# A change to a kernel

A Trainium2 kernel in raw Bass. Each change is traced through the code before it is run; then its result is given, and at the end why.

## The inputs

From the reference program:

~~~python
D_MODEL = 2048
BATCH = 1
SEQ = 512
DEPTH = 2
DEC_BATCH = 8
DEC_SEQ = 4
PAST_LEN = 1024
PAGE_SIZE = 128
N_A_LAYERS = DEPTH // 2
N_B_LAYERS = DEPTH - N_A_LAYERS
D_RNN = (D_MODEL * 5) // 4
LRU_BLOCK = 256
N_LRU_BLOCKS = D_RNN // LRU_BLOCK
CONV_W = 4
LRU_C = 8.0
HEAD_DIM = 128
N_HEADS = D_MODEL // HEAD_DIM
KV_HEADS = 4
GROUP = N_HEADS // KV_HEADS
ATT_WIDTH = N_HEADS * HEAD_DIM
KV_WIDTH = KV_HEADS * HEAD_DIM
Q_BLOCK = 128
LOGIT_BIAS_INIT = -8.0
EPS = 1e-6
kernel_name = "yoco_rglru_stickbreaking_step"
~~~

The reference program's inputs, by name, type and shape:

~~~text
x_prompt: float32 [1, 512, 2048]
x_sample: float32 [8, 4, 2048]
cache_k: float32 [80, 128, 4, 128]
cache_v: float32 [80, 128, 4, 128]
state_conv: float32 [8, 1, 3, 2560]
state_h: float32 [8, 1, 2560]
page_table: int32 [8, 8]
g_pre: float32 [2, 2048]
g_post: float32 [2, 2048]
a_w_in: float32 [1, 2048, 5120]
a_conv_w: float32 [1, 4, 2560]
a_conv_b: float32 [1, 2560]
a_w_r: float32 [1, 10, 256, 256]
a_b_r: float32 [1, 2560]
a_w_i: float32 [1, 10, 256, 256]
a_b_i: float32 [1, 2560]
a_lambda: float32 [1, 2560]
a_w_out: float32 [1, 2560, 2048]
kv_norm: float32 [2048]
w_k: float32 [2048, 512]
w_v: float32 [2048, 512]
b_w_in: float32 [1, 2048, 4096]
b_logit: float32 [1, 16]
b_w_out: float32 [1, 2048, 2048]
~~~

## The kernel

This version passes the check below. Parts that the changes do not touch are left out, as marked.

~~~python
from contextlib import ExitStack
import concourse.bass as bass
from concourse import mybir
F32 = mybir.dt.float32
F32R = mybir.dt.float32r
BF16 = mybir.dt.bfloat16
I32 = mybir.dt.int32
ALU = mybir.AluOpType
ACT = mybir.ActivationFunctionType
P = 128
D = 2048
KD = D // P
# ... lines 13 to 16 left out
HALF = TOK // 2
# ... lines 18 to 32 left out
UT = 8
# ... lines 34 to 37 left out
G_PRE0, G_PRE1, G_POST0, G_POST1, G_KV = range(5)
# ... lines 39 to 45 left out
B_FULL, B_SPLIT = KD - 6, 6
# ... lines 47 to 52 left out
E_FULL, E_SPLIT = KD - 6, 6
EH0 = E0 + 2 * E_FULL
H_UNITS = 4 * E_SPLIT
UNITS = EH0 + H_UNITS
# ... lines 57 to 59 left out
SQ3 = B_FULL + 2 * B_SPLIT
SE0 = SD0 + 2 * NKV + 2 * NH
SH0 = SE0 + E_FULL
RESIDUAL_AT = [2 * E_SPLIT + 2 + o * 9 // KD for o in range(KD)]
# ... lines 64 to 66 left out
LAST_PAIRS = E_FULL // 2 - 1
# ... lines 68 to 86 left out
    def done(self, ins):
        ins.then_inc(self.sem, 1)
        self.local += 1
        self.eng.wait_ge(self.sem, self.origin + self.local)
# ... lines 91 to 96 left out
def build(nc, a, out):
    ctx = ExitStack()
    with ctx:
        def sem(name):
            return ctx.enter_context(nc.semaphore(name))
        base = (nc.sbuf_base + 31) // 32 * 32 if isinstance(nc.sbuf_base, int) else 0
        at = [base]
        def sb(name, shape, dt=F32, offset=None):
            size = 2 if dt is BF16 else 4
            for n in shape[1:]:
                size *= n
            if offset is None:
                offset = at[0]
                at[0] += (size + 31) // 32 * 32
# ... lines 111 to 117 stand in the diff
        T, T_AT = sb("T", [P, 12, 572])
        RS, _ = sb("RS", [P, TOK])
        CH, CH_AT = sb("CH", [P, KR, CROWS])
        C8, _ = sb("C8", [P, 2, KR])
        SM, _ = sb("SM", [P, 8, KR])
        GN, _ = sb("GN", [P, KD, 5])
        SO, SO_AT = sb("SO", [P, KR, SCOLS])
        IDN, _ = sb("IDN", [P, P])
        ONE, _ = sb("ONE", [P, P])
        TRI, _ = sb("TRI", [P, 2, P], F32R)
        HIDE, _ = sb("HIDE", [P, 2 * P], BF16)
        IDR, _ = sb("IDR", [P, P], BF16)
        BIAS, _ = sb("BIAS", [P, NH])
        QS, QS_AT = sb("QS", [P, NH * NS + GRP * NT])
        KST, _ = sb("KST", [P, NKV, NS])
        VST, _ = sb("VST", [P, KVW])
        PT, _ = sb("PT", [1, NB * NPAGE], I32)
        KVP = [sb("KVP0", [P, 4, SEQ], F32R, offset=GWS_AT)[0], sb("KVP1", [P, 4, SEQ], F32R, offset=Y_AT + KD * TOK * 4)[0]]
        KPG = [sb("KPG0", [P, 4, KVW], offset=GWS_AT)[0], sb("KPG1", [P, 4, KVW], offset=U_AT + 2 * KD * TOK * 4)[0]]
        VPG, _ = sb("VPG", [P, 4, KVW], offset=U_AT + 2 * KD * TOK * 4 + 4 * KVW * 4)
        KPT, _ = sb("KPT", [P, 4, KVW], offset=Y_AT + KD * TOK * 4)
        WPT, _ = sb("WPT", [P, 2, SEQ], offset=GW_AT)
        RUN, _ = sb("RUN", [P, SEQ], offset=CH_AT)
        NEW, _ = sb("NEW", [P, KR * SCOLS], offset=SO_AT)
        YO, _ = sb("YO", [P, 3, D], offset=U_AT)
        YO0, _ = sb("YO0", [P, 2, D], offset=U_AT + 2 * KD * TOK * 4)
        RAW2, _ = sb("RAW2", [P, 2, UT, P], offset=GWS_AT)
        WS2, _ = sb("WS2", [P, 2, UT, P], F32R, offset=Y_AT + KD * TOK * 4)
        WS3, _ = sb("WS3", [P, 2, UT, P], F32R, offset=T_AT + 8 * 572 * 4)
        WSX, _ = sb("WSX", [P, 2, 2, UT, P], F32R, offset=U_AT + 32 * TOK * 4)
        NRM, _ = sb("NRM", [P, TOK], offset=U_AT + 32 * TOK * 4)
        XT, _ = sb("XT", [P, 3, 2, KQ, HALF], F32R, offset=Y_AT + 4 * TOK * 4)
        SUMS, _ = sb("SUMS", [P, 4, KQ, P], offset=Y_AT + 16 * TOK * 4)
        WSS, _ = sb("WSS", [P, 2, 2, KQ, P], F32R, offset=U_AT + 36 * TOK * 4)
        SNAP, _ = sb("SNAP", [P, 4, HALF], offset=QS_AT)
        XD0, _ = sb("XD0", [P, 2, KQ, HALF], offset=Y_AT + 16 * TOK * 4)
        XD1, _ = sb("XD1", [P, 2, KQ, HALF], offset=U_AT + 36 * TOK * 4)
# ... lines 155 to 160 stand in the diff
        DEPS, _ = sb("DEPS", [P, 1])
        SSQ, _ = sb("SSQ", [P, 4, 5])
        RT, _ = sb("RT", [P, 5, 5])
        xin, _ = sb("xin", [P, 5, D], offset=Y_AT)
        prow, _ = sb("prow", [CROWS, RNN], offset=GW_AT)
        grow, _ = sb("grow", [5, D], offset=U_AT + 20 * TOK * 4)
        srow, _ = sb("srow", [SCOLS, RNN], offset=GW_AT)
        PS = ctx.enter_context(nc.psum_tensor("PS", [P, 2, 2, 512], F32))
        Z = ctx.enter_context(nc.psum_tensor("Z", [P, 2, 2, 512], F32))
        xT = nc.dram_tensor("scratch_x", (KD, P, TOK), F32, kind="Internal").ap()
        x1T = nc.dram_tensor("scratch_x1", (KD, P, TOK), F32, kind="Internal").ap()
# ... lines 172 to 175 left out
        x_back = [sem(f"x_back{n}") for n in range(4)]
        x_back2 = [sem(f"x_back2{n}") for n in range(4)]
# ... lines 178 to 218 left out
        y_sum = sem("y_sum")
# ... lines 220 to 258 left out
        w_low = sem("w_low")
        unit_done = sem("unit_done")
        strip_out = sem("strip_out")
# ... lines 262 to 270 left out
        x_sq = sem("x_sq")
        sq_sum = sem("sq_sum")
# ... lines 273 to 328 left out
        def halves(ap):
            return ap.rearrange("p (a n) -> p a n", a=2)
        HALF_COLS = (0, P, HALF - P)
        def half(h):
            return slice(h * HALF, (h + 1) * HALF)
# ... lines 334 to 339 stand in the diff
        def b_tiles(v):
            return B_TILES[v % 3] if v < BH_UNITS else UT
        def pair(i, q):
            return 8 * i + 4 * q, 2 * (i - 1) + q
        def last_pair(e):
# ... lines 345 to 349 left out
        def c_bank(q, j, h):
            return (PS[:, 0] if j == 0 else (PS, Z)[q][:, 1])[:, h, 0:HALF]
        A_BANK = Z[:, 0, 0, 0:HALF]
        def gate_bank(n, i):
            return Z[:, n % 2] if i == 0 else (PS[:, 1], Z[:, 0], PS[:, 1], Z[:, 0] if i == NBLK - 1 else PS[:, 0])[n]
        def y_at(kt):
            return Y_GROUP[kt // 4] + kt % 4
        def half_raw(v):
            return (raw, RAW2)[v // 2 % 2][:, v % 2]
# ... lines 359 to 378 left out
        def _(sp):
# ... lines 380 to 387 left out
            def load_unit(m, slot, src, tiles=UT, reused=True):
                if reused:
                    sp.wait_ge(w_low, m - 1)
                sp.dma_start(raw[:, slot, 0:tiles, :], src).then_inc(unit_in[slot], 16)
# ... lines 392 to 432 left out
            sp.dma_start(BIAS[:], a["b_logit"].to_broadcast([P, NH])).then_inc(bias_in, 16)
# ... lines 434 to 449 left out
            def reload(h, o):
# ... lines 451 to 453 left out
                sp.dma_start(T[:, o % 4, half(h)], xT[o][:, half(h)]).then_inc((x_back, x_back2)[h][o % 4], 16)
# ... lines 455 to 466 left out
            def load_half_b(v):
                if v < 2:
                    sp.wait_ge(w_low, BH0 + v - 1)
                elif v < 4:
                    sp.wait_ge(state_out, 64)
                else:
                    sp.wait_ge(w_low, BH0 + v - 3)
# ... lines 474 to 490 left out
            for o in range(KD):
                sp.wait_ge(x1_sum[0], o + 1)
                sp.wait_ge(x1_sum[1], o + 1)
                sp.dma_start(x1T[o], Y[:, o, :]).then_inc(x1_kept, 16)
# ... lines 495 to 542 left out
            def load_last_pair(e):
                m, p, done = last_pair(e)
                for u in range(2):
                    for s in range(2):
                        if u:
                            sp.wait_ge(w_sum, s_base(p) + 4 - s)
                        col = (2 + 2 * e + s) * P
# ... lines 550 to 563 stand in the diff
                if v >= 4:
                    sp.wait_ge(w_low, EH0 + v - 3)
                elif v < 2:
                    sp.wait_ge(w_low, EH0 + v - 1)
                else:
                    sp.wait_ge(s_done, 3 * (PAIRS + LAST_PAIRS))
# ... lines 570 to 581 stand in the diff
                cols = slice(n * SEQ, (n + 1) * SEQ)
                sp.dma_start(y_p[0].rearrange("(t p) d -> p t d", p=P)[:, 2:4, cols], YO[:, 0:2, cols]).then_inc(stored, 16)
                sp.dma_start(y_s[:, cols], YO[0:NS, 2, cols]).then_inc(stored, 16)
            sp.wait_ge(stored, 128)
            sp.wait_ge(state_out, 64)
# ... lines 587 to 590 left out
        def _(pool):
# ... lines 592 to 611 left out
            def fold(of, m, slot, gain):
                pool.wait_ge(unit_in[slot], of * 8 + 16 * (m // 2 + 1 - RING2))
                g = GN[:, slot * UT:(slot + 1) * UT, gain:gain + 1].to_broadcast([P, UT, P])
                pool.tensor_tensor(raw[:, slot], raw[:, slot], g, ALU.mult).then_inc(w_fold, 1)
            def fold_first(n):
# ... lines 617 to 621 left out
                g = GN[:, n % 2 * UT:(n % 2 + 1) * UT, G_KV:G_KV + 1].to_broadcast([P, UT, P])
                pool.tensor_tensor(half_raw(v), half_raw(v), g, ALU.mult).then_inc(w_fold, 1)
            def add_square(n, par, norm_no, first):
                pool.wait_ge(x_sq, n + 1)
                sq = T[:, 4 + par, 0:TOK]
                if first:
                    if norm_no:
                        if norm_no == 1:
                            pool.wait_ge(ms_done, 1)
                        else:
                            pool.wait_ge(sq_sum, SQ3)
                    ins = pool.tensor_copy(T[:, 6, 0:TOK], sq)
                else:
                    pool.wait_ge(sq_sum, n)
                    ins = pool.tensor_tensor(T[:, 6, 0:TOK], T[:, 6, 0:TOK], sq, ALU.add)
# ... lines 637 to 654 left out
            def add_half_square(hs):
                cols = half(hs // B_SPLIT)
                pool.wait_ge(x_sq, B_FULL + hs + 1)
                pool.wait_ge(sq_sum, B_FULL + hs)
                pool.tensor_tensor(T[:, 6, cols], T[:, 6, cols], T[:, 4 + hs % 2, cols], ALU.add).then_inc(sq_sum, 1)
            for hs in range(2 * B_SPLIT - 2):
                if hs != B_SPLIT - 1:
                    add_half_square(hs)
# ... lines 663 to 692 left out
            for n in range(2):
                add_square(SQ3 + n, n, 3, n == 0)
            with pool.Fori(1, E_FULL // 2) as i:
                for n in range(2):
                    add_square(i * 2 + (SQ3 + n), n, 3, False)
# ... lines 698 to 701 left out
            for hs in range(2 * E_SPLIT):
                if hs % E_SPLIT == E_SPLIT - 1:
                    continue
                n = SQ3 + E_FULL + hs
                cols = half(hs // E_SPLIT)
                pool.wait_ge(x_sq, n + 1)
                pool.wait_ge(sq_sum, n)
                pool.tensor_tensor(T[:, 6, cols], T[:, 6, cols], T[:, 4 + hs % 2, cols], ALU.add).then_inc(sq_sum, 1)
# ... lines 710 to 712 left out
        def _(pe):
# ... lines 714 to 722 left out
            def unit(m, slot, s, tiles, hi_of, lo_of, first, last, wait_tile=None, at_tile=None):
                pe.wait_ge(w_low, m + 1)
# ... lines 725 to 731 left out
                ins.then_inc(unit_done, 1)
# ... lines 733 to 758 left out
            def first_tile(kt, strips=(0, 1)):
# ... lines 760 to 763 left out
                for s in strips:
                    if kt % UT == 0:
                        pe.wait_ge(w_low, 2 * (kt // UT) + s + 1)
                    ins = two_halves(PS[:, s], w[:, s, 0, kt % UT, :], w[:, s, 1, kt % UT, :], kt, KD + kt, kt == 0, kt == KD - 1)
                    if kt % UT == UT - 1:
                        ins.then_inc(unit_done, 1)
# ... lines 770 to 813 left out
            def two_strips(i, q):
                m, p = pair(i, q)
                pe.wait_ge(w_low, m + 1)
# ... lines 817 to 830 left out
                pe.wait_ge(w_low, m + 2)
# ... lines 832 to 835 left out
                pe.wait_ge(w_low, m + 3)
# ... lines 837 to 840 left out
                straight(0, q, 0, range(KQ, UT), False, False).then_inc(unit_done, 1)
                pe.wait_ge(s_low, DIFFS + 4 * p + 4)
                product(c_bank(q, 0, 1), s_of(0), x_of(KQ, 1), False, True, s_done)
                pe.wait_ge(w_low, m + 4)
                pe.wait_ge(p5_out, p + 1)
                straight(1, q, 1, range(UT), False, True).then_inc(unit_done, 1)
# ... lines 847 to 910 left out
            def half_unit_b(v):
                hs, o, h = b_strip(v)
                u = v % 3
                pe.wait_ge(w_low, BH0 + v + 1)
                if u == 0:
                    pe.wait_ge(strip_out, SBH0 + hs - 1)
# ... lines 917 to 921 left out
                ins.then_inc(unit_done, 1)
            def token_sums(z, h, last, squares):
                pe.matmul(z, ONE[:], T[:, 6, half(h)], start=True, stop=False, skip_group_check=True)
                pe.wait_ge(x_sq, squares)
# ... lines 926 to 950 left out
            pe.wait_ge(w_low, D0 + 1)
# ... lines 952 to 954 left out
            pe.wait_ge(w_low, D0 + 3)
            for kt in range(UT):
                first_head(0, kt, 1)
            for s in range(2):
                if s:
                    pe.wait_ge(w_low, D0 + 4)
# ... lines 961 to 965 left out
            for kt in range(KD):
                for s in range(2):
# ... lines 968 to 970 left out
                    if kt % UT == UT - 1:
                        ins.then_inc(unit_done, 1)
# ... lines 973 to 1178 left out
            def first_half(u, h, at_tile=None):
                pe.wait_ge(w_low, E0 + u + 1)
# ... lines 1181 to 1186 left out
                for c in range(UT):
# ... lines 1188 to 1191 left out
                    ins = three_pass(PS[:, 0, h, 0:HALF], WS[:, u, 0, c, :], WS[:, u, 1, c, :], U[:, x_hi(kt), cols],
                                     U[:, x_lo(kt), cols], kt == 0, kt == KD - 1)
                if h == 1:
                    ins.then_inc(unit_done, 1)
# ... lines 1196 to 1212 left out
            def last_strips(e):
                m, p, done = last_pair(e)
                q = e % 2
                pe.wait_ge(w_low, m + 1)
# ... lines 1217 to 1219 left out
                product(c_bank(q, 0, 0), w_of(0, KQ), x_of(KQ, 0), True, False, unit_done)
# ... lines 1221 to 1224 left out
                pe.wait_ge(w_low, m + 2)
                product(c_bank(q, 1, 0), w_of(1, KQ), xe_of(2), True, False, unit_done)
# ... lines 1227 to 1229 left out
                pe.wait_ge(w_low, m + 3)
# ... lines 1231 to 1234 left out
                straight(0, q, 0, range(KQ, UT), False, False).then_inc(unit_done, 1)
                pe.wait_ge(s_low, s_base(p) + 4)
                product(c_bank(q, 0, 1), e_of(0), x_of(KQ, 1), False, True, s_done)
                pe.wait_ge(w_low, m + 4)
                pe.wait_ge(p5_out, p + 1)
                straight(1, q, 1, range(UT), False, True).then_inc(unit_done, 1)
            for e in range(LAST_PAIRS):
                last_strips(e)
            def half_unit(v):
                hs, o, h = split_strip(v)
                u = v % 2
# ... lines 1246 to 1251 stand in the diff
                    ins = three_pass(PS[:, o % 2, h, 0:HALF], parts[:, 0, c, :], parts[:, 1, c, :],
                                     U[:, x_hi(kt), half(h)], U[:, x_lo(kt), half(h)], kt == 0, kt == KD - 1)
                ins.then_inc(unit_done, 1)
            def half_sums(h):
                if h == 1:
                    pe.wait_ge(y_sum, 1)
                pe.wait_ge(sq_sum, SQ3 + E_FULL + E_SPLIT * (h + 1) - 1)
# ... lines 1259 to 1265 stand in the diff
                    c = (2 * h + t) * P
                    ins = pe.transpose(Z[:, 1, o % 2, t * P:(t + 1) * P], Y[:, o, c:c + P], IDN[:])
                if h == 1:
                    ins = pe.transpose(Z[0:NS, 0, o % 2, 0:P], Y[:, o, SEQ:TOK], IDN[:])
                ins.then_inc(yt_done, 1)
            for v in range(H_UNITS):
                half_unit(v)
                if v == 2 * E_SPLIT:
# ... lines 1274 to 1278 left out
            for o in range(KD):
                if RESIDUAL_AT[o] + 2 >= H_UNITS:
# ... lines 1281 to 1284 left out
        def _(act):
            def high(m, slot, n, tiles=UT, done=None, folded=False):
                act.wait_ge(unit_done, m - 1 if done is None else done)
# ... lines 1288 to 1291 left out
                nc.scalar.activation(WS[:, slot, 0, 0:tiles, :], raw[:, slot, 0:tiles, :], ACT.Copy).then_inc(w_high, 1)
# ... lines 1293 to 1296 left out
            def root2():
                for h in range(2):
                    act.wait_ge(x1_squares[h], KD)
                seed(3, halves(RS[:]), Z[:, 0, :, 0:HALF])
# ... lines 1301 to 1304 left out
            def square_x(c, t):
# ... lines 1306 to 1309 left out
                nc.scalar.activation(T[0:rows, 4 + n % 2, 0:4 * P], xin[0:rows, t, c * 4 * P:(c + 1) * 4 * P], ACT.Square,
                                     accum_out=SSQ[0:rows, c, t:t + 1]).then_inc(ssq_done, 1)
            def x_split(f):
                act.wait_ge(x_out, f + 1)
                nc.scalar.activation(U[:, f, :], T[:, f % 4, 0:TOK], ACT.Copy,
                                     scale=GN[:, f, G_PRE0:G_PRE0 + 1]).then_inc(x_high, 1)
            def first_split(m):
                if m < 4:
                    act.wait_ge(unit_in[m % 2], 16 * (m // 2 + 1))
                    nc.scalar.activation((WS, WSX)[m // 2][:, m % 2, 0], raw[:, m % 2], ACT.Copy).then_inc(w_high, 1)
# ... lines 1320 to 1355 left out
            def chain_square(i):
                for j in range(2):
                    act.wait_ge(decay, i * 4 + 3 + j)
                    nc.scalar.activation(T[:, 10 + j, 0:TOK], T[:, 4 + j, 0:TOK], ACT.Square).then_inc(a_square, 1)
# ... lines 1360 to 1363 left out
            def sigmoid_gate(i, j):
                act.wait_ge(strip_out, i * 4 + (3 + j))
                nc.scalar.activation(T[:, j, SW:SW + TOK], Y[:, (2 * i + j) % 4, :], ACT.Sigmoid).then_inc(sg_ready, 1)
            def y_split(kt):
# ... lines 1368 to 1373 left out
                elif kt < 2 + KD:
                    act.wait_ge(unit_done, A_UNITS)
                else:
                    act.wait_ge(gates_done, 4 * NBLK)
                nc.scalar.activation(U[:, y_slot(kt, 0), :], Y[:, y_at(kt), :], ACT.Copy).then_inc(y_high, 1)
            def y_back(n):
                act.dma_start(Y[:, Y_GROUP[n]:Y_GROUP[n] + 4, :], yT[4 * n:4 * n + 4].rearrange("t p n -> p t n")).then_inc(into_y[n], 16)
            def y_store(i):
                act.wait_ge(y_done, 2 * i + 2)
                act.dma_start(yT[2 * i:2 * i + 2].rearrange("t p n -> p t n"), Y[:, 2 * i % 4:2 * i % 4 + 2, :]).then_inc(y_kept, 16)
# ... lines 1384 to 1386 left out
            def first_sum(m, p):
                act.wait_ge(unit_done, m)
                sum_high(p, 1, WS[:, 1, 0, 0:KQ, :])
            def second_half(m):
                act.wait_ge(unit_done, m)
                act.wait_ge(unit_in[1], loads(m))
                nc.scalar.activation(WS[:, 1, 0, KQ:UT, :], raw[:, 1, KQ:UT, :], ACT.Copy).then_inc(w_high, 1)
# ... lines 1394 to 1414 left out
            def x_scaled(kt):
                act.wait_ge(into_y[kt // 4], 48)
                nc.scalar.activation(XX[:, kt, :], XX[:, kt, :], ACT.Copy, scale=GN[:, kt, G_PRE0:G_PRE0 + 1]).then_inc(x_high, 1)
# ... lines 1418 to 1420 left out
            def keep(p, n):
                nc.scalar.activation(SNAP[:, n], A_BANK, ACT.Copy).then_inc(snap, 1)
# ... lines 1423 to 1438 left out
            def first_block():
# ... lines 1440 to 1450 left out
                act.wait_ge(unit_done, 7)
# ... lines 1452 to 1560 left out
            def square(n, par, src):
                if not isinstance(n, int) or n >= 2:
                    act.wait_ge(sq_sum, n - 1)
                nc.scalar.activation(T[:, 4 + par, 0:TOK], src, ACT.Square).then_inc(x_sq, 1)
            def pair_b(i, first):
                for n in range(6):
# ... lines 1567 to 1573 left out
                            y_split(kt)
                    if n == (5 if first else 4):
                        act.wait_ge(strip_out, i * 2 + (SB0 + 1))
                        square(i * 2, 0, y_one(Y[:, bass.ds(i * 2, 1), :]))
# ... lines 1578 to 1583 stand in the diff
                if v < 2:
                    act.wait_ge(unit_done, BH0 + v - 1)
                elif v >= 4:
                    act.wait_ge(unit_done, BH0 + v - 3)
                if v >= BH_UNITS:
# ... lines 1589 to 1594 left out
            def half_square_b(hs):
                o, h = b_strip(3 * hs)[1:]
                act.wait_ge(strip_out, SBH0 + hs + 1)
                act.wait_ge(sq_sum, B_FULL + hs - 1)
                nc.scalar.activation(T[:, 4 + hs % 2, half(h)], Y[:, o, half(h)], ACT.Square).then_inc(x_sq, 1)
            def first_root(h):
                act.wait_ge(sq_sum, B_FULL + B_SPLIT * (h + 1))
                seed(1 + h, RS[:, half(h)], Z[:, 1, 1, 0:HALF])
            def x1_split(h, o):
                act.wait_ge(x1_sum[h], o + 1)
                nc.scalar.activation(U[:, o, half(h)], Y[:, o, half(h)], ACT.Copy).then_inc(x1_high[h], 1)
# ... lines 1606 to 1609 left out
                nc.scalar.activation(T[:, 4 + o % 2, half(h)], Y[:, o, half(h)], ACT.Square).then_inc(x1_sq[h], 1)
# ... lines 1611 to 1625 left out
            for o in range(KD):
                x1_split(1, o)
                if o in (UT - 2, UT):
# ... lines 1629 to 1631 left out
                    nc.scalar.activation(T[:, 6 + which, half(0)], PS[:, which, 0, 0:HALF], ACT.Copy)
                if o == UT + 1:
                    high(D0 + 4, 0, 0, done=D0 + 1, folded=True)
            for which in range(2):
                act.wait_ge(unit_done, D0 + 3 + which)
                act.wait_ge(sq_sum, SQ3)
                nc.scalar.activation(T[:, 6 + which, half(1)], PS[:, which, 1, 0:HALF], ACT.Copy).then_inc(strip_out, 1)
# ... lines 1639 to 1687 left out
            def k_split(k):
                if k == 0:
                    act.wait_ge(kv_scaled, 1)
                    act.wait_ge(w_low, D0 + 4)
# ... lines 1692 to 1702 left out
            def gate_sigmoid(i, k, g):
# ... lines 1704 to 1707 left out
                src = T[:, 6, 0:TOK] if g else Y[:, k * GRP, :]
                nc.scalar.activation(T[:, 8, 0:TOK], src, ACT.Sigmoid).then_inc(sgb_ready, 1)
                if n < NH - 1:
                    act.preload_act_table_set("natural_log_exp_and_others")
# ... lines 1712 to 1757 left out
            def y2_split(o):
                act.wait_ge(unit_done, E0 - 1 if o < UT else E0)
                act.wait_ge(silu_done, GATES.index((o // GRP, o % GRP)) + 1)
                nc.scalar.activation(U[:, o, 0:SEQ], Y[:, o, 0:SEQ], ACT.Copy).then_inc(y2_high, 1)
            act.wait_ge(bias_in, 16)
            for n in range(4, D_UNITS):
# ... lines 1764 to 1784 left out
                if n == FIRST_STEP:
                    act.preload_act_table_set("natural_log_exp_and_others")
# ... lines 1787 to 1814 left out
                if n == D_UNITS - 1:
                    for o in range(4, UT):
                        y2_split(o)
                    act.preload_act_table_set("sigmoid_and_others")
                if kind == "gate" and j >= 1:
                    gate_sigmoid(n // 2 - 1, k, g)
            for j in range(D_UNITS - PAGES_AT - 2, NHALF):
                weight_copy(event(j))
            gate_sigmoid(D_UNITS // 2 - 1, NKV - 1, GRP - 1)
            high(E0 + 1, 1, (E0 + 1) // 2 - RING2)
            for o in range(UT, KD):
# ... lines 1826 to 1831 stand in the diff
                act.wait_ge(w_sum, s_base(PAIRS) - DIFFS + n + 1)
                nc.scalar.activation(to, (XD0, XDE)[n // 2][:, n % 2], ACT.Copy).then_inc(s_high, 1)
            high(E0 + 2, 0, (E0 + 2) // 2 - RING2)
            act.wait_ge(y2_new, 1)
# ... lines 1836 to 1841 left out
            def square_of(o):
                act.wait_ge(strip_out, SE0 + o + 1)
                square(SQ3 + o, o % 2, Y[:, o, :])
# ... lines 1845 to 1862 left out
                act.wait_ge(strip_out, done)
                keep(p, 2)
                high(m + 4, 0, (m + 4) // 2 - RING2)
            for e in range(LAST_PAIRS):
                last_strips(e)
# ... lines 1868 to 1876 stand in the diff
            def stage(h, o):
                act.wait_ge(yt_done, KD * h + o + 1)
                cols = slice(o * P, (o + 1) * P)
                if h == 1:
                    nc.scalar.activation(YO[0:NS, 2, cols], Z[0:NS, 0, o % 2, 0:P], ACT.Copy)
                nc.scalar.activation((YO0, YO)[h][:, 0:2, cols], Z[:, 1, o % 2, 0:2 * P].rearrange("p (t n) -> p t n", t=2),
                                     ACT.Copy).then_inc(yt_out, 1)
            def half_high(v):
                if v >= 4:
                    act.wait_ge(unit_done, EH0 + v - 3)
                elif v < 2:
                    act.wait_ge(unit_done, EH0 + v - 1)
# ... lines 1889 to 1892 left out
                else:
                    act.wait_ge(unit_in[v % 2], 16 * (EH0 // 2 - RING2 + v // 4 + 1))
                nc.scalar.activation(half_parts(v)[:, 0], half_raw(v), ACT.Copy).then_inc(w_high, 1)
            half_high(1)
            square_of(E_FULL - 1)
            for v in range(H_UNITS):
                if v + 2 < H_UNITS:
# ... lines 1900 to 1902 left out
                if v == 2 * E_SPLIT + 1:
# ... lines 1904 to 1907 left out
            half_square(2 * E_SPLIT - 1)
            half_root(1)
            for o in range(KD):
                if RESIDUAL_AT[o] + 3 >= H_UNITS:
# ... lines 1912 to 1915 left out
        def _(dve):
            steps = Steps(dve, dve_step)
            V = nc.vector
            def low(m, slot, tiles=UT):
                dve.wait_ge(w_high, m + 1)
                V.tensor_tensor(WS[:, slot, 1, 0:tiles, :], raw[:, slot, 0:tiles, :],
                                WS[:, slot, 0, 0:tiles, :].bitcast(F32), ALU.subtract).then_inc(w_low, 1)
            V.memset(SSQ[:], 0.0).then_inc(ssq_clear, 1)
            dve.wait_ge(rows_t, 1)
            rows = PS[:, 1, 0, 0:5 * KD].rearrange("p (t c) -> p t c", c=5)
            V.tensor_copy(GN[:, :, 0:1], rows[:, :, 0:1])
            V.tensor_scalar(GN[:, :, 1:5], rows[:, :, 1:5], ROOT_D, None, ALU.mult).then_inc(rows_c, 1)
            def refine(n, r, t, total):
                dve.wait_ge(ms_root, n)
                ins = V.scalar_tensor_tensor(t, total, D * EPS, r, ALU.add, ALU.mult)
# ... lines 1931 to 1936 left out
                steps.done(V.scalar_tensor_tensor(r, t, 1.5, r, ALU.add, ALU.mult))
            def first_rest(m):
                dve.wait_ge(w_high, m + 1)
                ws = (WS, WSX)[m // 2 % 2] if m < 4 else WS
                V.tensor_tensor(ws[:, m % 2, 1], raw[:, m % 2], ws[:, m % 2, 0].bitcast(F32), ALU.subtract).then_inc(w_low, 1)
# ... lines 1942 to 1952 left out
            def x_rest(f):
                dve.wait_ge(x_high, f + 1)
                V.scalar_tensor_tensor(U[:, KD + f, :], T[:, f % 4, 0:TOK], GN[:, f, G_PRE0:G_PRE0 + 1],
                                       U[:, f, :].bitcast(F32), ALU.mult, ALU.subtract).then_inc(x_low, 1)
            ms, y, r, t = (RT[:, n, :] for n in range(4))
            for f in range(KD):
# ... lines 1959 to 1966 left out
                if f == KD - 2:
                    dve.wait_ge(ssq_done, 20)
                    steps.done(V.tensor_tensor(SSQ[:, 0:2, :], SSQ[:, 0:2, :], SSQ[:, 2:4, :], ALU.add))
                    steps.done(V.tensor_tensor(ms, SSQ[:, 0, :], SSQ[:, 1, :], ALU.add))
                    V.tensor_scalar(ms, ms, 1.0 / D, EPS, ALU.mult, ALU.add).then_inc(ms_out, 1)
# ... lines 1972 to 1975 left out
            steps.done(V.tensor_scalar(t, t, -0.5, 1.5, ALU.mult, ALU.add))
# ... lines 1977 to 1982 left out
            steps.done(V.tensor_copy(RS[:], z_flat(0)))
# ... lines 1984 to 1986 left out
            def norm2():
                low(D0 + 5, 1)
                refine(4, halves(RS[:]), halves(NRM[:]), Z[:, 0, :, 0:HALF])
            def y_tile(i, j):
                return Y[:, (2 * i + j) % 4, :]
# ... lines 1992 to 1995 left out
            def branch_half(i, j, h, c):
                xp = T[:, j, :]
                if h == 0:
                    V.tensor_tensor(xp[:, SW:SW + HALF], c, RS[:, 0:HALF], ALU.mult)
                    return
                V.tensor_tensor(xp[:, SW + HALF:XPS], c[:, 0:SEQ - HALF], RS[:, HALF:SEQ], ALU.mult)
                V.tensor_tensor(sequences(xp)[:, :, SW:SW + NT], c[:, SEQ - HALF:HALF].rearrange("p (b t) -> p b t", t=NT),
                                RS[:, SEQ:TOK].rearrange("p (b t) -> p b t", t=NT), ALU.mult).then_inc(strip_out, 1)
# ... lines 2004 to 2009 left out
            def first_strip_low(i, q):
                m, p = pair(i, q)
                dve.wait_ge(unit_done, m + 3)
# ... lines 2013 to 2022 left out
            def second_strip(i, q):
                m, p = pair(i, q)
                dve.wait_ge(unit_done, m + 4)
# ... lines 2026 to 2033 left out
            def p5_sum(p, q):
                dve.wait_ge(snap, 3 * p + 2)
                dve.wait_ge(p_done, 2 * p + 2)
                V.tensor_tensor(SNAP[:, 1], SNAP[:, 1], c_bank(q, 1, 1), ALU.add).then_inc(p5_out, 1)
# ... lines 2038 to 2041 left out
            def weight_sums(m, p):
# ... lines 2043 to 2046 left out
                V.tensor_tensor(SUMS[:, 0], a21, a22, ALU.add).then_inc(w_sum, 1)
# ... lines 2048 to 2052 left out
            def second_weights(m, p):
                sum_low(p, 1, WS[:, 1, :, 0:KQ, :])
                dve.wait_ge(w_high, m + 2)
                V.tensor_tensor(WS[:, 1, 1, KQ:UT, :], raw[:, 1, KQ:UT, :], WS[:, 1, 0, KQ:UT, :].bitcast(F32),
                                ALU.subtract).then_inc(w_low, 1)
# ... lines 2058 to 2071 left out
            def first_strip(j):
                dve.wait_ge(unit_done, 3 + j)
                branch_half(0, j, 0, PS[:, j, 0, 0:HALF])
                branch_half(0, j, 1, PS[:, j, 1, 0:HALF])
            def out_gate(i, j):
                dve.wait_ge(unit_done, 4 + 2 * (j + 1))
                V.tensor_tensor(halves(y_tile(i, j)), PS[:, j % 2, :, 0:HALF], halves(RS[:]), ALU.mult).then_inc(strip_out, 1)
# ... lines 2079 to 2085 left out
            def one_minus_a2(i):
                for j in range(2):
                    dve.wait_ge(a_square, i * 2 + (j + 1))
                    q = T[:, 10 + j, 0:TOK]
                    V.scalar_tensor_tensor(q, q, 1.0, T[:, 8 + j, 0:TOK], ALU.add, ALU.mult).then_inc(q_ready, 1)
# ... lines 2091 to 2227 left out
            def out_tile(of, m, n, par):
                dve.wait_ge(unit_done, m)
                V.tensor_copy(halves(y_one(Y[:, bass.ds(of + n, 1), :])), PS[:, par, :, 0:HALF]).then_inc(strip_out, 1)
# ... lines 2231 to 2252 left out
            def half_low_b(v):
                dve.wait_ge(w_high, BH0 + v + 1)
                parts = half_parts(v)[:, :, 0:b_tiles(v)]
                V.tensor_tensor(parts[:, 1], half_raw(v)[:, 0:b_tiles(v)], parts[:, 0].bitcast(F32), ALU.subtract).then_inc(w_low, 1)
            def half_out_b(hs):
                o, h = b_strip(3 * hs)[1:]
                dve.wait_ge(unit_done, BH0 + 3 * hs + 3)
                V.tensor_copy(Y[:, o, half(h)], PS[:, o % 2, h, 0:HALF]).then_inc(strip_out, 1)
            def first_norm(h):
                refine(2 + h, RS[:, half(h)], T[:, 7, half(h)], Z[:, 1, 1, 0:HALF])
            def x1_tile(h, o):
                y = Y[:, o, half(h)]
                steps.done(V.scalar_tensor_tensor(y, y, GN[:, o, G_POST0:G_POST0 + 1], RS[:, half(h)], ALU.mult, ALU.mult))
                dve.wait_ge((x_back, x_back2)[h][o % 4], 16 * (o // 4 + 1))
                V.tensor_tensor(y, y, T[:, o % 4, half(h)], ALU.add).then_inc(x1_sum[h], 1)
            def x1_rest(h, o):
                dve.wait_ge(x1_high[h], o + 1)
                V.tensor_tensor(U[:, KD + o, half(h)], Y[:, o, half(h)], U[:, o, half(h)].bitcast(F32), ALU.subtract).then_inc(x1_low[h], 1)
# ... lines 2271 to 2297 left out
            for which in range(2):
                dve.wait_ge(strip_out, SD0 + 1 + which)
                V.tensor_tensor(T[:, 6 + which, 0:TOK], T[:, 6 + which, 0:TOK], RS[:], ALU.mult).then_inc(kv_scaled, 1)
# ... lines 2301 to 2303 left out
            def softplus(k, g, s):
# ... lines 2305 to 2308 left out
                V.scalar_tensor_tensor(T[:, 2, q], T[:, 0, q], 0.0, T[:, 1, q], ALU.max, ALU.add).then_inc(sp_ready, 1)
# ... lines 2310 to 2332 left out
            def strip(i):
                kind, k, g = STRIPS[i]
                ps = PS[:, i % 2]
                dve.wait_ge(unit_done, D0 + 2 * i + 2)
                if kind == "q":
# ... lines 2338 to 2340 left out
                    V.tensor_tensor(qs, ps[:, 1, SEQ - HALF:HALF].rearrange("p (b t) -> p b t", t=NT),
                                    RS[:, SEQ:TOK].rearrange("p (b t) -> p b t", t=NT), ALU.mult).then_inc(strip_out, 1)
# ... lines 2343 to 2352 left out
                V.tensor_tensor(halves(to), ps[:, :, 0:HALF], halves(RS[:]), ALU.mult).then_inc(strip_out, 1)
# ... lines 2354 to 2401 left out
            def new_logits():
# ... lines 2403 to 2406 left out
                V.tensor_scalar(new_z, SC[:, 0:NS], SCALE, LBIAS, ALU.mult, ALU.add).then_inc(d_zout, 1)
# ... lines 2408 to 2425 left out
            def logits(j):
# ... lines 2427 to 2429 left out
                V.tensor_scalar(DZ[j % 2], SC, SCALE, LBIAS, ALU.mult, ALU.add).then_inc(d_zout, 1)
            def run_sums(j):
# ... lines 2432 to 2439 left out
                V.tensor_tensor_scan(DI[j % 2][:, ::-1], RUN[:, ::-1], DL[j % 2][:, ::-1], 0.0, ALU.mult, ALU.add).then_inc(d_scan, 1)
                dve.wait_ge(d_scan, j + 1)
                V.tensor_tensor(DZ[j % 2], DZ[j % 2], DI[j % 2], ALU.subtract).then_inc(d_arg, 1)
            def y2_rest(o):
                dve.wait_ge(y2_high, o + 1)
                V.tensor_tensor(U[:, KD + o, 0:SEQ], Y[:, o, 0:SEQ], U[:, o, 0:SEQ].bitcast(F32), ALU.subtract).then_inc(y2_low, 1)
# ... lines 2446 to 2500 left out
            for h in range(2):
                dve.wait_ge(silu_done, NH)
                dve.wait_ge(d_turned, h + 1)
                for k in range(NKV):
                    n0 = SEQ + 4 * h * NT
                    y = Y[:, k * GRP:(k + 1) * GRP, n0:n0 + 4 * NT].rearrange("p g (b t) -> p g b t", t=NT)
# ... lines 2507 to 2511 left out
            V.tensor_tensor(U[:, KD:2 * KD, SEQ:TOK], Y[:, 0:KD, SEQ:TOK], U[:, 0:KD, SEQ:TOK].bitcast(F32),
# ... lines 2513 to 2519 left out
            def first_half_out(e):
                m, p, done = last_pair(e)
                dve.wait_ge(unit_done, m + 3)
                dve.wait_ge(snap, 3 * p + 1)
                V.tensor_tensor(Y[:, 2 + 2 * e, half(0)], SNAP[:, 0], c_bank(e % 2, 0, 0), ALU.add)
            def second_half_out(e):
                m, p, done = last_pair(e)
                dve.wait_ge(s_done, 3 * p + 3)
                V.tensor_tensor(Y[:, 2 + 2 * e, half(1)], SNAP[:, 1], c_bank(e % 2, 0, 1), ALU.add).then_inc(strip_out, 1)
            def other_strip_out(e):
                m, p, done = last_pair(e)
                dve.wait_ge(unit_done, m + 4)
                dve.wait_ge(snap, 3 * p + 3)
                V.tensor_tensor(Y[:, 3 + 2 * e, half(0)], SNAP[:, 2], c_bank(e % 2, 1, 0), ALU.add)
                V.tensor_tensor(Y[:, 3 + 2 * e, half(1)], SNAP[:, 2], c_bank(e % 2, 1, 1), ALU.add).then_inc(strip_out, 1)
# ... lines 2535 to 2553 left out
            last_difference(0, XD0[:, 0], Y[:, 0:KQ, half(1)], Y[:, 0:KQ, half(0)])
            last_difference(1, XD0[:, 1], Y[:, KQ:UT, half(1)], XD0[:, 0])
            last_difference(2, XDE[:, 0], Y[:, KQ:UT, half(0)], XD0[:, 1])
# ... lines 2557 to 2559 left out
            last_difference(3, XDE[:, 1], Y[:, KQ:UT, half(1)], Y[:, 0:KQ, half(1)])
            last_difference_low(2, XTE[2])
            out_tile(0, E0 + 2, 0, 0)
            low(E0 + 4, 0)
            last_difference_low(3, XTE[1])
            weight_sums(E0 + 4, PAIRS)
            for e in range(LAST_PAIRS):
                last_strips(e)
            other_strip_out(LAST_PAIRS - 1)
# ... lines 2569 to 2582 stand in the diff
                V.tensor_tensor(parts[:, 1], half_raw(v), parts[:, 0].bitcast(F32), ALU.subtract).then_inc(w_low, 1)
            half_low(1)
            for v in range(H_UNITS):
                if v + 2 < H_UNITS:
                    half_low(v + 2)
                if v and v % 2 == 0:
                    half_out(v // 2 - 1)
                if v == 2 * E_SPLIT + 1:
# ... lines 2591 to 2601 stand in the diff
_OUTS = [(1, SEQ, D), (NB, NT, D), (1, 1, SW, RNN), (1, 1, RNN), (1, SEQ, NKV, DH), (1, SEQ, NKV, DH),
         (NB, 1, SW, RNN), (NB, 1, RNN), (NB, NT, NKV, DH), (NB, NT, NKV, DH)]
def kernel(**inputs):
    import numpy as _np
    import concourse.bacc as _bacc
# ... lines 2607 to 2619 left out
~~~

## The check

Each version is built for the chip and then run in the instruction-level simulator with its race detector on. The run must end, and the outputs must be finite and agree with the reference within bounds. A version can fail by a data race, a semaphore race, a deadlock, NaN or inf, wrong values, a read of memory that it has not written, or a refusal by the build. The simulator fills memory that was never written with NaN and refuses most reads of bytes that still belong to an earlier tile. The race detector takes semaphore waits and drains, with what follows from them, as order. Queue order serves between TensorE's matmuls and transposes, except in the row-tile case below; on another engine it does not order a compute instruction's write after an earlier compute instruction's read, whatever the distance. It also counts as data races, when nothing orders them, two engines on one PSUM bank and 32-partition quadrant, reads included; two matmuls from different row tiles of one tiling mode into one bank and quadrant; and two Pool instructions in which different Q7 cores both read or both write the same 16 partitions, the cores being counted from each operand's start partition. A wait on an engine's compute instruction covers its earlier compute instructions. Most reads of SBUF or PSUM bytes last written under another tensor's name are refused, padding included.

## Change 1, to the kernel above

~~~diff
--- before.py
+++ after.py
@@ -111,7 +111,7 @@
             return nc.alloc_sbuf_tensor_at(name, list(shape), dt, offset=offset), offset
         U, U_AT = sb("U", [P, 40, TOK], F32R)
         Y, Y_AT = sb("Y", [P, KR, TOK])
-        raw, _ = sb("raw", [P, 2, UT, P])
+        raw, RAW_AT = sb("raw", [P, 2, UT, P])
         WS, _ = sb("WS", [P, 2, 2, UT, P], F32R)
         GW, GW_AT = sb("GW", [P, 2, 2, BLK])
         GWS, GWS_AT = sb("GWS", [P, 2, 2, 2, BLK], F32R)
@@ -155,6 +155,7 @@
         WSE, _ = sb("WSE", [P, 2, 2, KQ, P], F32R, offset=GWS_AT)
         XTE = [sb(f"XTE{n}", [P, 2, KQ, HALF], F32R, offset=at_)[0] for n, at_ in
                enumerate((U_AT + 32 * TOK * 4, Y_AT + 10 * TOK * 4, U_AT + 36 * TOK * 4, T_AT))]
+        XR, _ = sb("XR", [P, 4, HALF], offset=RAW_AT)
         XDE, _ = sb("XDE", [P, 2, KQ, HALF], offset=T_AT + 8 * 572 * 4)
         WARM, _ = sb("WARM", [P, 1])
         XX, _ = sb("XX", [P, UT, TOK], offset=Y_AT + 8 * TOK * 4)
@@ -334,6 +335,8 @@
         def split_strip(v):
             hs = v // 2
             return hs, E_FULL + hs % E_SPLIT, hs // E_SPLIT
+        def residual_place(g):
+            return (T[:, 0:4, half(1)], T[:, 0:4, half(0)], SNAP[:], XR[:])[g]
         def b_strip(v):
             hs = v // 3
             return hs, B_FULL + hs % B_SPLIT, hs // B_SPLIT
@@ -550,14 +553,16 @@
                         load_unit(m + 2 * u + s, s, w_out_b[:, u * UT:(u + 1) * UT, col:col + P])
             for e in range(LAST_PAIRS):
                 load_last_pair(e)
-            def reload_half(h, o):
-                n = KD * h + o
+            def reload_half(o):
                 sp.wait_ge(x1_kept, 16 * KD)
-                if n >= 4:
-                    sp.wait_ge(y_sum, n - 3)
+                if o >= 4:
+                    sp.wait_ge(y_sum, o - 3)
                 else:
                     sp.wait_ge(d_out, 1)
-                sp.dma_start(T[:, o % 4, half(h)], x1T[o][:, half(h)]).then_inc(x_back[o % 4], 16)
+                sp.dma_start(T[:, o % 4, half(0)], x1T[o][:, half(0)]).then_inc(x_back[o % 4], 16)
+            def reload_second(g):
+                sp.dma_start(residual_place(g), x1T[4 * g:4 * g + 4][:, :, half(1)].rearrange("t p n -> p t n"))\
+                    .then_inc(x_back2[g], 16)
             for v in range(H_UNITS):
                 hs, o, h = split_strip(v)
                 u = v % 2
@@ -570,12 +575,17 @@
                 sp.dma_start(half_raw(v), w_out_b[:, u * UT:(u + 1) * UT, o * P:(o + 1) * P])                    .then_inc((unit_in, half_in)[v // 2 % 2][u], 16)
                 if v == 2 * E_SPLIT:
                     for r in range(4):
-                        reload_half(0, r)
+                        reload_half(r)
+                    reload_second(0)
+                    sp.wait_ge(strip_out, SH0)
+                    reload_second(2)
                 for r in range(4, KD):
                     if min(RESIDUAL_AT[r - 4] + 4, H_UNITS - 1) == v:
-                        reload_half(0, r)
-            for o in range(KD):
-                reload_half(1, o)
+                        reload_half(r)
+            sp.wait_ge(w_low, EH0 + H_UNITS - 2)
+            reload_second(3)
+            sp.wait_ge(y_sum, KD)
+            reload_second(1)
             y_p, y_s = out[0], out[1].rearrange("b t d -> (b t) d")
             for n in range(4):
                 sp.wait_ge(yt_out, KD + 4 * n + 4)
@@ -1246,6 +1256,8 @@
                 pe.wait_ge(w_low, EH0 + v + 1)
                 if u == 0:
                     pe.wait_ge(strip_out, SH0 + hs - 1)
+                    if hs >= E_SPLIT + 2:
+                        pe.wait_ge(x_sq, SQ3 + E_FULL + hs - 1)
                 parts = half_parts(v)
                 for c in range(UT):
                     kt = u * UT + c
@@ -1259,7 +1271,7 @@
                 token_sums(Z[:, 0, 1, 0:HALF], h, (2 * E_SPLIT - 1) % 2, SQ3 + E_FULL + E_SPLIT * (h + 1))
             def turn_out(h, o):
                 n = KD * h + o
-                pe.wait_ge(y_sum, n + 1)
+                pe.wait_ge(y_sum, KD + o // 2 + 1 if h else o + 1)
                 if n >= 2:
                     pe.wait_ge(yt_out, n - 1)
                 for t in range(2):
@@ -1578,6 +1590,7 @@
                 act.wait_ge(strip_out, i * 2 + (SB0 + 2))
                 square(i * 2 + 1, 1, y_one(Y[:, bass.ds(i * 2 + 1, 1), :]))
             pair_b(0, True)
+            act.preload_act_table_set("natural_log_exp_and_others")
             with act.Fori(1, B_FULL // 2) as i:
                 pair_b(i, False)
             def half_high_b(v):
@@ -1826,6 +1839,7 @@
                 y2_split(o)
                 if o == 10:
                     sums_copy(1)
+            act.preload_act_table_set("natural_log_exp_and_others")
             act.wait_ge(d_out, 1)
             nc.scalar.activation(U[:, 0:KD, SEQ:TOK], Y[:, 0:KD, SEQ:TOK], ACT.Copy).then_inc(y2_new_high, 1)
             def last_difference_high(n, to):
@@ -1868,9 +1882,13 @@
             square_of(E_FULL - 2)
             def half_square(hs):
                 o, h = split_strip(2 * hs)[1:]
-                act.wait_ge(strip_out, SH0 + hs + 1)
+                if h:
+                    act.wait_ge(unit_done, EH0 + 2 * hs + 2)
+                else:
+                    act.wait_ge(strip_out, SH0 + hs + 1)
                 act.wait_ge(sq_sum, SQ3 + E_FULL + hs - 1)
-                nc.scalar.activation(T[:, 4 + hs % 2, half(h)], Y[:, o, half(h)], ACT.Square).then_inc(x_sq, 1)
+                of = PS[:, o % 2, h, 0:HALF] if h else Y[:, o, half(h)]
+                nc.scalar.activation(T[:, 4 + hs % 2, half(h)], of, ACT.Square).then_inc(x_sq, 1)
             def half_root(h):
                 act.wait_ge(sq_sum, SQ3 + E_FULL + E_SPLIT * (h + 1))
                 seed(4 + h, RS[:, half(h)], Z[:, 0, 1, 0:HALF])
@@ -2569,14 +2587,28 @@
             def half_out(hs):
                 o, h = split_strip(2 * hs)[1:]
                 dve.wait_ge(unit_done, EH0 + 2 * hs + 2)
-                V.tensor_copy(Y[:, o, half(h)], PS[:, o % 2, h, 0:HALF]).then_inc(strip_out, 1)
+                if h:
+                    V.tensor_scalar(Y[:, o, half(1)], PS[:, o % 2, 1, 0:HALF], GN[:, o, G_POST1:G_POST1 + 1], None,
+                                    ALU.mult).then_inc(strip_out, 1)
+                else:
+                    V.tensor_copy(Y[:, o, half(0)], PS[:, o % 2, 0, 0:HALF]).then_inc(strip_out, 1)
+            def weighted(o):
+                dve.wait_ge(x_sq, SQ3 + o + 1)
+                V.tensor_scalar(Y[:, o, half(1)], Y[:, o, half(1)], GN[:, o, G_POST1:G_POST1 + 1], None, ALU.mult)
             def half_norm(h):
                 refine(5 + h, RS[:, half(h)], T[:, 7, half(h)], Z[:, 0, 1, 0:HALF])
-            def half_residual(h, o):
-                y = Y[:, o, half(h)]
-                steps.done(V.scalar_tensor_tensor(y, y, GN[:, o, G_POST1:G_POST1 + 1], RS[:, half(h)], ALU.mult, ALU.mult))
-                dve.wait_ge(x_back[o % 4], 16 * (5 + 4 * h + o // 4))
-                V.tensor_tensor(y, y, T[:, o % 4, half(h)], ALU.add).then_inc(y_sum, 1)
+            def half_residual(o):
+                y = Y[:, o, half(0)]
+                steps.done(V.scalar_tensor_tensor(y, y, GN[:, o, G_POST1:G_POST1 + 1], RS[:, half(0)], ALU.mult, ALU.mult))
+                dve.wait_ge(x_back[o % 4], 16 * (5 + o // 4))
+                V.tensor_tensor(y, y, T[:, o % 4, half(0)], ALU.add).then_inc(y_sum, 1)
+            def second_residual(o):
+                g, c = divmod(o, 4)
+                y = Y[:, o:o + 2, half(1)]
+                steps.done(V.tensor_tensor(y, y, RS[:, half(1)].rearrange("p (o n) -> p o n", o=1).to_broadcast([P, 2, HALF]), ALU.mult))
+                if c == 0:
+                    dve.wait_ge(x_back2[g], 16 * 5)
+                V.tensor_tensor(y, y, residual_place(g)[:, c:c + 2], ALU.add).then_inc(y_sum, 1)
             def half_low(v):
                 dve.wait_ge(w_high, EH0 + v + 1)
                 parts = half_parts(v)
@@ -2591,11 +2623,13 @@
                     half_norm(0)
                 for o in range(KD):
                     if RESIDUAL_AT[o] == v:
-                        half_residual(0, o)
+                        half_residual(o)
+                if 1 <= v <= E_FULL:
+                    weighted(v - 1)
             half_out(2 * E_SPLIT - 1)
             half_norm(1)
-            for o in range(KD):
-                half_residual(1, o)
+            for o in range(0, KD, 2):
+                second_residual(o)
 _INS = ["x_prompt", "x_sample", "cache_k", "cache_v", "state_conv", "state_h", "page_table", "g_pre", "g_post",
         "a_w_in", "a_conv_w", "a_conv_b", "a_w_r", "a_b_r", "a_w_i", "a_b_i", "a_lambda", "a_w_out", "kv_norm",
         "w_k", "w_v", "b_w_in", "b_logit", "b_w_out"]
~~~

### Trace

1. The hunks in order.
- `raw` now also yields `RAW_AT`.
- New alias `XR`, `[P, 4, HALF]` F32, at `RAW_AT`.
- `residual_place(g)`: T rows 0..3 half 1, T rows 0..3 half 0, `SNAP`, `XR`.
- SP: `reload_half` serves half 0 only; `reload_second(g)` loads four x1T tiles and increments `x_back2[g]`.
- SP order: groups 0 and 2 at v = 12, group 3 after a `w_low` wait, group 1 after `y_sum >= KD`.
- PE `half_unit`: new `x_sq` wait for hs >= 8.
- PE `turn_out`: `y_sum` count for h = 1.
- ACT: two table preloads.
- ACT `half_square`: for h = 1 it waits on `unit_done` and reads `PS` instead of `Y`.
- DVE: `half_out` scales from `PS` for h = 1; new `weighted`, `second_residual`.

2. Constants. KD = 16, E_FULL = 10, E_SPLIT = 6, H_UNITS = 24. TOK is left out; the uses `SEQ:TOK` and 8 × 4 sample tokens give 544, so HALF = 272. `split_strip(2*hs)` gives o = 10 + hs % 6, h = hs // 6. `RESIDUAL_AT[o] = 14 + o*9//16` runs from 14 to 22.

3. Who touches `PS[:, o % 2, h, 0:HALF]` for h = 1? `PS` is `[P, 2, 2, 512]` F32, so each index pair is one 2 KiB bank, over all 128 partitions.
- PE writes it in units v = 2hs and 2hs+1. After unit v, `unit_done` = EH0 + v + 1, so EH0 + 2hs + 2 after the second.
- DVE: `dve.wait_ge(unit_done, EH0 + 2 * hs + 2)`, then `V.tensor_scalar(Y[:, o, half(1)], PS[:, o % 2, 1, 0:HALF], ...)`.
- ACT: `act.wait_ge(unit_done, EH0 + 2 * hs + 2)`, `act.wait_ge(sq_sum, SQ3 + E_FULL + hs - 1)`, then the `Square` of `PS[:, o % 2, h, 0:HALF]`.
Both engines are released by the same count and read the same bank and quadrants. Before the change ACT read `Y` behind `strip_out >= SH0 + hs + 1`; the `if h:` branch drops that wait.

4. Does anything place the ACT read after the DVE read? Take hs = 6: o = 10, bank `PS[:, 0, 1]`, count EH0 + 14. The `sq_sum` wait is SQ3 + 15, raised through squares of earlier strips. Those follow `half_out` of hs <= 5 only. ACT's other waits in the loop (among them `half_high`: `unit_done`, `unit_in`; `stage`: `yt_done`; `half_root`: `sq_sum`) are candidates. `half_high(v)` rests on a DMA behind `w_low >= EH0 + v - 3`. DVE issues `half_low(v + 2)` before `half_out(v // 2 - 1)` in each trip, so `half_out(6)` at v = 14 lies after `half_low(16)`. A chain through `w_low` needs `half_low(17)`, count EH0 + 18, which first gates the load of unit 21. That is well beyond the point where square 6 must be issued, since the new PE wait needs it before unit 16. The call site of `half_square` in the loop is left out.

5. The last trip is printed. ACT runs `half_square(11)` after its loop: o = 15, bank `PS[:, 1, 1]`, `unit_done >= EH0 + 24`, `sq_sum >= SQ3 + 20`. DVE runs `half_out(11)` after its loop with the same `unit_done` count. What DVE does after `half_out(11)` is `half_norm(1)`, whose `refine` waits on `ms_root` from `half_root(1)`, which ACT issues after `half_square(11)`. So no increment that DVE makes at or after `half_out(11)`, other than `strip_out`, can precede the square, and `half_square` has no `strip_out` wait for h = 1. A hidden ACT wait on that `strip_out` count is not suggested by any printed line.

6. The other direction: does DVE wait for ACT's square? `half_out` holds only the `unit_done` wait. `weighted` waits `x_sq >= SQ3 + o + 1` for o <= 9, at most SQ3 + 10, the full strips. Indirectly, unit 22 on PE waits `x_sq >= SQ3 + 10 + 11 - 1` = SQ3 + 20, which covers squares up to hs = 9. Square 11 raises `x_sq` to SQ3 + 22, and it cannot precede `unit_done` EH0 + 24, after which DVE waits for nothing before its read of `PS[:, 1, 1]`. The two reads of `PS[:, 1, 1]` are unordered. The Trainium skill, "PSUM — Partial Sum Buffer", states that ScalarE and VectorE on one bank and quadrant collide even when both only read, and the check counts this as a data race. The same holds for hs = 6 to 11.

7. PE rewrite of the bank. Strip hs reuses the bank of hs − 2. Square hs − 2 raises `x_sq` to SQ3 + 10 + hs − 1, exactly the new wait; `strip_out >= SH0 + hs - 1` covers DVE's read. For hs = 6, 7 the bank's earlier readers precede SH0. This side is closed.

8. `XR`. It takes 4 × 272 × 4 = 4352 bytes; one slot of `raw` is 8 × 128 × 4 = 4096, both 8192. `half_raw(v)` uses `raw` when v // 2 is even: last v = 20, 21; units 22, 23 use `RAW2`. `w_low >= EH0 + 22` is `half_low(21)` done, which followed `w_high` for ACT's read. The DMA writes `XR` under its own name before `second_residual` reads it behind `x_back2[3]`. Both slots are free in time.

9. `SNAP`. Its last reader is `other_strip_out(LAST_PAIRS - 1)`, with LAST_PAIRS = 4, giving strips 8, 9 and `strip_out` = SE0 + 10 = SH0. `sp.wait_ge(strip_out, SH0)` matches.

10. T groups. Group 0 follows `reload_half(0..3)` with the `x1_kept` and `d_out` waits that the old half-0 loads used; half 1 columns are disjoint from half 0. Group 1 overwrites T half 0 after `y_sum >= 16`, the last `half_residual`. `x_back2[n]` stood at 64 from four earlier `reload(1, o)` loads each, per `16 * (o // 4 + 1)`; one more DMA gives 80 = `16 * 5`. For c = 2 the wait was already made at c = 0.

11. `y_sum` counts. Half 0 gives 16; each `second_residual` adds 1, ending at 24. `turn_out(1, o)` waits 17 + o // 2: o = 0, 1 need 17, o = 15 needs 24. All are reachable, so no hang here.

12. `weighted(o)` at v = 1..10 waits for the full square of strip o, which read `Y[:, o, :]` after `strip_out`, covering the write too. Its result is read by `second_residual` after later `steps.done` waits on DVE. `weighted(9)` needs `square_of(9)`, issued after `half_high(1)` and needing only earlier `strip_out`. Values: square of raw output, then gain × RS + residual, as before.

13. The preloads change no memory operands; the same call exists elsewhere, and what the builder does before a `Fori` is left out. A PSUM tensor input with an SBUF pointer scalar is legal on VectorE.

14. Weighing. Counts, aliases and values close. The ACT and DVE reads of one PSUM bank in steps 3 to 6 have no order on any schedule, first at hs = 6 and provably at hs = 11. The forecast is a data race by PSUM bank conflict.

Verdict before the run: it fails with a data race (chance of passing: 4 in 100).

### Result

The version failed with a data race.

~~~text
PsumBankConflict: PSUM bank conflict (core 0): Activation READ(PS) and the earlier DVE READ(PS) both use PSUM bank 1, partitions 0-31, and nothing orders them: the earlier instruction is DVE instruction #1904 and engine Activation is only synchronized with DVE instructions through #1898.
Prior Instruction I-25313 : DVE TensorScalarPtr wait:S[unit_done]>=260 out=[dt.float32@Y_50_set+5712:[[10880, 128], [1, 272]]] in=[dt.float32@PS_set+512:[[2048, 128], [1, 272]], dt.float32@GN_60_set+53:[[80, 128], [1, 1]]] op0=AluOpType.mult reverse0=False op1=AluOpType.bypass reverse1=False apply_transpose=False is_tensor_scalar_addr=False is_scalar_tensor_tensor=False is_tensor_tensor_scan=False negate_second_output=False  update:S[strip_out]++1
Current Instruction I-21232 : ACT Activation wait:S[sq_sum]>=37 out=[dt.float32@T_55_set+2560:[[6864, 128], [1, 272]]] in=[dt.float32@PS_set+512:[[2048, 128], [1, 272]], 0, 1, 0] func=ActivationFunctionType.Square  update:S[x_sq]++1
~~~

## Trying a fix

Step 3 found it. `PS_set+512` is `PS[:, 0, 1]`, `Y_50_set+5712` is o = 10, half 1; ACT's `sq_sum` 37 is hs = 6 and DVE's `unit_done` 260 is EH0 + 14. The `if h:` branch of `half_square` must again wait for `half_out` through `strip_out`.

~~~diff
--- before.py
+++ after.py
@@ -1883,8 +1883,5 @@
             def half_square(hs):
                 o, h = split_strip(2 * hs)[1:]
-                if h:
-                    act.wait_ge(unit_done, EH0 + 2 * hs + 2)
-                else:
-                    act.wait_ge(strip_out, SH0 + hs + 1)
+                act.wait_ge(strip_out, SH0 + hs + 1)
                 act.wait_ge(sq_sum, SQ3 + E_FULL + hs - 1)
                 of = PS[:, o % 2, h, 0:HALF] if h else Y[:, o, half(h)]
~~~

`strip_out` at SH0 + hs + 1 puts the square after DVE's read, and DVE's own `unit_done` wait covers the matmuls. PE's `x_sq` wait still keeps the square ahead of the bank's rewrite. The risk is a cycle: unit 2hs needs square hs − 2, hence `half_out(hs - 2)`, which stands behind `half_low(2 * hs)`, needing only units through 2hs − 4. The original kernel had this wait. A hidden fault in the reload aliases remains possible. Chance of passing: 87 in 100.

The patched version passed the check.

The run confirms that the `strip_out` wait orders the two reads and closes no cycle; the patched version was not run on a chip. That no cycle arises rests on the left-out order of `half_high` and `half_square` in the ACT loop: a `half_square(hs - 2)` issued ahead of `half_high(2 * hs)` would wait for a `half_out` that itself stands behind that `half_high`. The patch cures the fault with a true order, and ACT still squares from `PS`. Given up is the square's release by the matmuls alone: it again stands behind `half_out`. The reload, alias and preload hunks passed with the rest; no run tested one alone.

## Why change 1 failed

The deciding rule stands in the check and in the Trainium skill, "PSUM — Partial Sum Buffer": two engines on one bank and quadrant collide, reads included, giving a hardware error and mostly wrong data. On the chip the run would be open to both whenever the two reads overlap in time. Before the change ACT read `Y` there, so only DVE read the bank, and `strip_out` ordered the copy before the square.

The trace in hindsight. The forecast was right, and step 3 decided it. The result settles the doubt of step 4, where the loop call of `half_square` was left out: hs = 6 is indeed unordered and is the pair reported. The message names only that pair; for hs = 7 to 10 step 6 also rests on the place of that call in the loop. Step 4 is wrong that the `w_low` count EH0 + 18 first gates the load of unit 21: PE's unit 17 waits for the same count, but it comes after unit 16 and so after square 6, and the conclusion stands. Step 12 is wrong that `square_of(9)` needs only earlier `strip_out`: `square` also waits for `sq_sum >= n - 1`, here SQ3 + 8, which comes from earlier squares. It also confirms step 2's inferred TOK = 544 and HALF = 272. Resting on left-out lines: step 5's link from `half_root(1)` to `ms_root` through `seed`, step 7's earlier readers for hs = 6, 7, step 10's `x_back2` count of 64, and step 13's preloads. The patched version alters none of the loads or preloads and passed in the simulator.

To carry over. When a ScalarE read is moved from an SBUF copy to the PSUM bank that VectorE also evacuates, check that a wait, direct or through a chain of waits, places one of the two reads after the other's completion. A shared wait on the matmul's count does not order them against each other. The rule holds for any two engines on one bank and quadrant, reads and writes alike.
